# A change to a kernel

A Trainium2 kernel in raw Bass. Each change is traced through the code before it is run; then its result is given, and at the end why.

## The inputs

From the reference program:

~~~python
D_MODEL = 1024
BATCH = 1
SEQ = 256
DEPTH = 2
DEC_BATCH = 8
DEC_SEQ = 8
PAST_LEN = 2048
PAGE_SIZE = 128
N_META = 16
GDN_HEADS = 4
GDN_DK = 128
GDN_DV = 128
GDN_QK_W = GDN_HEADS * GDN_DK
GDN_V_W = GDN_HEADS * GDN_DV
GDN_CONV = 4
GDN_CONV_CH = 2 * GDN_QK_W + GDN_V_W
CHUNK = 64
SC_CH = D_MODEL - GDN_V_W
SC_CONV = 3
D_FF = 2816
NORM_EPS = 1e-6
L2_EPS = 1e-6
OFF_Q = 0
OFF_K = OFF_Q + GDN_QK_W
OFF_V = OFF_K + GDN_QK_W
OFF_Z = OFF_V + GDN_V_W
OFF_BETA = OFF_Z + GDN_V_W
OFF_A = OFF_BETA + GDN_HEADS
OFF_B = OFF_A + GDN_HEADS
OFF_C = OFF_B + SC_CH
OFF_H = OFF_C + SC_CH
PROJ_W = OFF_H + SC_CH
kernel_name = "hymba_gdn_shortconv_macaron_step"
_drawn_inputs = setup_inputs
def setup_inputs(seed: int = 0) -> dict:
    key = jax.random.key(seed)
    ks = jax.random.split(key, 20)
    nrm = jax.random.normal
    dt = jnp.exp(jax.random.uniform(ks[9], (DEPTH, GDN_HEADS), minval=math.log(1e-3), maxval=math.log(1e-1)))
    return {
        "x_prompt": nrm(ks[0], (BATCH, SEQ, D_MODEL), jnp.float32),
        "x_sample": nrm(ks[1], (DEC_BATCH, DEC_SEQ, D_MODEL), jnp.float32),
        "state_gdn": 0.1 * nrm(ks[2], (DEPTH, DEC_BATCH, GDN_HEADS, GDN_DK, GDN_DV), jnp.float32),
        "cache_gdn_conv": nrm(ks[3], (DEPTH, DEC_BATCH, GDN_CONV - 1, GDN_CONV_CH), jnp.float32),
        "cache_sconv": nrm(ks[4], (DEPTH, DEC_BATCH, SC_CONV - 1, SC_CH), jnp.float32),
        "meta_tokens": nrm(ks[5], (N_META, D_MODEL), jnp.float32),
        "w_in": nrm(ks[6], (DEPTH, D_MODEL, PROJ_W), jnp.float32) * D_MODEL ** -0.5,
        "w_out": nrm(ks[7], (DEPTH, D_MODEL, D_MODEL), jnp.float32) * D_MODEL ** -0.5,
        "conv_gdn": nrm(ks[8], (DEPTH, GDN_CONV, GDN_CONV_CH), jnp.float32) * GDN_CONV ** -0.5,
        "conv_sc": nrm(ks[10], (DEPTH, SC_CONV, SC_CH), jnp.float32) * SC_CONV ** -0.5,
        "a_log": jnp.log(jax.random.uniform(ks[11], (DEPTH, GDN_HEADS), minval=1.0, maxval=16.0)),
        "dt_bias": dt + jnp.log(-jnp.expm1(-dt)),
        "gdn_norm": 1.0 + 0.01 * nrm(ks[12], (DEPTH, GDN_DV), jnp.float32),
        "norm_gains": 1.0 + 0.01 * nrm(ks[13], (DEPTH, 6, D_MODEL), jnp.float32),
        "ffn1_gate": nrm(ks[14], (DEPTH, D_MODEL, D_FF), jnp.float32) * D_MODEL ** -0.5,
        "ffn1_up": nrm(ks[15], (DEPTH, D_MODEL, D_FF), jnp.float32) * D_MODEL ** -0.5,
        "ffn1_down": nrm(ks[16], (DEPTH, D_FF, D_MODEL), jnp.float32) * D_FF ** -0.5,
        "ffn2_gate": nrm(ks[17], (DEPTH, D_MODEL, D_FF), jnp.float32) * D_MODEL ** -0.5,
        "ffn2_up": nrm(ks[18], (DEPTH, D_MODEL, D_FF), jnp.float32) * D_MODEL ** -0.5,
        "ffn2_down": nrm(ks[19], (DEPTH, D_FF, D_MODEL), jnp.float32) * D_FF ** -0.5,
    }
def setup_inputs(seed=0):
    import zlib
    import numpy as np
    out = dict(_drawn_inputs(seed))
    spreads = {}
    factors = {}
    for name, (base, spread) in spreads.items():
        noise = np.random.default_rng([zlib.crc32(name.encode()), seed]).standard_normal(out[name].shape)
        drawn = base * np.exp(spread * noise) if base else spread * noise
        out[name] = jnp.asarray(drawn.astype(out[name].dtype))
    for name, factor in factors.items():
        out[name] = (out[name] * factor).astype(out[name].dtype)
    return out
~~~

## The kernel

This version passes the check below. Parts that the changes do not touch are left out, as marked.

~~~python
from contextlib import ExitStack
import numpy as np
import concourse.bass as bass
from concourse import mybir
F32 = mybir.dt.float32
F32R = mybir.dt.float32r
ALU = mybir.AluOpType
ACT = mybir.ActivationFunctionType
P = 128
DEPTH = 2
D_MODEL = 1024
KT = D_MODEL // P
HEADS = 4
N_PROMPT, N_META = 256, 16
SEQS, SEQ_T = 8, 8
N_SAMPLE = SEQS * SEQ_T
T = N_PROMPT + N_SAMPLE + N_META
TT = 3
TP = TT * P
C_TILE = 2
META_AT = N_SAMPLE
D_FF = 2816
FT = D_FF // P
DH = FT // 2
QKV_T = 12
GW, SW = 4, 3
# ... lines 27 to 30 left out
G_LEN, S_LEN = G_SEQ0 + SEQS * G_STEP, S_SEQ0 + SEQS * S_STEP
N_UP, N_DOWN, N_IN, N_OUT = FT, 2 * KT, 14, 4
A_LEN, D_LEN = 2 * KT * P, DH * P
AT_UP = (0, N_UP + N_DOWN + N_IN + N_OUT)
AT_DOWN = (N_UP, N_UP + N_DOWN + N_IN + N_OUT + N_UP)
# ... lines 36 to 41 stand in the diff
PR_OUT = PR_IN + 2 * N_IN
PRODUCTS = 2 * (N_UP + N_DOWN) + 2 * N_IN + 2 * N_OUT
C_GAIN, C_CG, C_CS, C_GN = 0, 48, 96, 108
# ... lines 45 to 49 left out
ORDER = [2, 0, 1]
PARTS = 3
# ... lines 52 to 58 stand in the diff
        return c
    if c < AT_UP[1]:
        return PR_IN + 2 * (c - AT_IN) + 1
# ... lines 62 to 64 left out
def delta_stages():
    after = {("kst",): [(("vt", C_TILE), LAG)]}
    for n, t in enumerate(ORDER):
# ... lines 68 to 74 stand in the diff
        after["kt", t] = [(("x", t, levels[-1]), 1)]
        if n > 0:
            after["ks", t] = [(("st", ORDER[n - 1]), LAG), (("vt", t), LAG)]
# ... lines 78 to 96 left out
def mixer_steps():
    tiles, first = 2 * N_IN, 4
    end = (tiles - first) * PARTS
    steps = [("entry",), ("hi", 0, 0), ("hi", 0, 1), ("lo", 0), ("evac", 0), ("evac", 1), ("tap", 0), ("tap", 1),
             ("gate_rows",), ("evac", 2), ("evac", 3)]
    slot_work = [[] for _ in range(end)]
    slot_work[0] += [("gate_cols",), ("hi", 1, 0), ("conv", 0), ("hi", 1, 1)]
    slot_work[1] += [("gate_g",), ("lo", 1), ("conv", 1)]
    slot_work[2] += [("cum",)]
    slot_work[3] += [("gb", ORDER[0]), ("gb", ORDER[1])]
    slot_work[4] += [("gb", ORDER[2])]
# ... lines 108 to 125 stand in the diff
        slot_work[scores_at + 2 * n].append(("qk", t))
        slot_work[scores_at + 2 * n + 1].append(("kk", t))
    for i in range(QKV_T + 4, tiles - 1):
# ... lines 129 to 142 left out
    after = delta_stages()
    followers = {name: [] for name in after}
    for name, before in after.items():
# ... lines 146 to 155 left out
    at = {}
    def fill(now):
        chosen, products = [], 0
# ... lines 159 to 176 left out
    now, tail = end, [("finish",)]
    while left:
        assert now < end + 20
        steps += sum(fill(now), [])
# ... lines 181 to 188 stand in the diff
    "sn": "dve",
}
def delta_groups():
    order, left_psum, n = [], {}, {"dve": 0, "act": 0}
    for step in mixer_steps():
        if step[0] in EVACUATED_BY and step != ("o", C_TILE):
# ... lines 195 to 200 left out
    def __init__(self, sem, per_layer=0, by=1):
        self.sem, self.per, self.by = sem, per_layer, by
    def at(self, n, layer=0):
        return (layer * self.per + n + 1) * self.by
class Chain:
    def __init__(self, engine, sem):
        self.engine, self.sem, self.n = engine, sem, 0
    def step(self, ins):
        ins.then_inc(self.sem, 1)
        self.n += 1
        self.engine.wait_ge(self.sem, self.n)
def decoder_trunk(nc, io):
    ctx = ExitStack()
    with ctx:
# ... lines 215 to 231 left out
        X = sb("X", [P, KT, T])
        XH = sb("XH", [P, KT, TP], F32R)
        XL = sb("XL", [P, KT, TP], F32R)
        RAW = [sb(f"RAW{i}", [P, A_LEN]) for i in range(2)]
        WH = [sb(f"WH{i}", [P, A_LEN], F32R) for i in range(2)]
        WL = [sb(f"WL{i}", [P, A_LEN], F32R) for i in range(2)]
        W8R = sb("W8R", [P, KT * 8])
# ... lines 239 to 252 left out
        SQY = [sb(f"SQY{i}", [P, T]) for i in range(2)]
        ACCX = sb("ACCX", [P, TP])
        ACCY = sb("ACCY", [P, TP])
        TMP = [sb(f"TMP{i}", [P, T]) for i in range(2)]
# ... lines 257 to 267 left out
        (EXT,), at = stack(h_at, ("EXT", [P, QKV_T, G_LEN], F32))
        (NI, MI, XM0, XM1), e_end = stack(h_at, ("NI", [P, TT, HEADS, P], F32), ("MI", [P, TT, HEADS, P], F32),
                                          ("XM0", [P, HEADS, P], F32), ("XM1", [P, HEADS, P], F32))
# ... lines 271 to 273 left out
        (QKV, UEXT, ZS, BY, QKM), at = stack(
            at, ("QKV", [P, QKV_T, TP], F32), ("UEXT", [P, 4, S_LEN], F32), ("ZS", [P, HEADS, T], F32),
            ("BY", [P, 4, T], F32), ("QKM", [P, TT, HEADS, P], F32))
# ... lines 277 to 281 left out
        (VS, CV0, CV1, RB2), at = stack(g_at, ("VS", [P, TT, HEADS, P], F32), ("CV0", [P, G_LEN], F32),
                                   ("CV1", [P, G_LEN], F32), ("RB2", [P, T], F32))
# ... lines 284 to 286 left out
        (Y,), y_end = stack(y_at, ("Y", [P, KT, T], F32))
        (DA, EGB, KST), at = stack(y_at, ("DA", [P, TT, HEADS, P], F32), ("EGB", [P, HEADS, P], F32),
                                   ("KST", [P, HEADS, P], F32))
# ... lines 290 to 293 left out
        PS = ctx.enter_context(nc.psum_tensor("PS", [P, 8, 512], F32))
        GROUP_ORDER, LEFT_PSUM, N_EVAC = delta_groups()
        GROUP_INDEX = {name: n for n, name in enumerate(GROUP_ORDER)}
        def sig(name, per, by=1):
            return Signal(ctx.enter_context(nc.semaphore(name)), per, by)
        def sem(name):
            return ctx.enter_context(nc.semaphore(name))
# ... lines 301 to 303 left out
        raw_in = [sig(f"raw_in{i}", CHUNKS // 2, 16) for i in range(2)]
# ... lines 305 to 314 stand in the diff
            sig(n, 2 * FT) for n in ("gate_scaled", "up_scaled", "silu_done", "h_full", "h_hi", "h_lo"))
        hist_set = sig("hist_set", 1)
        proj_read = sig("proj_read", 2 * N_IN)
        tap0, conv_done = sig("tap0", QKV_T + 4), sig("conv_done", QKV_T)
# ... lines 319 to 323 left out
        qk_masked, q_decayed = sig("qk_masked", TT), sig("q_decayed", TT)
        seq_read, seq_keys, seq_out = sig("seq_read", 1), sig("seq_keys", 1), sig("seq_out", 1)
        new_hist = sig("new_hist", 2)
        key_norm, seq_copied = sig("key_norm", 1), sig("seq_copied", 1)
        small = sig("small", 1 + TT)
# ... lines 329 to 335 stand in the diff
        seq_spread = sig("seq_spread", 2 * HEADS)
        o_inv, o_full = sig("o_inv", TT), sig("o_full", TT)
        states_out, hist_out = sig("states_out", 2, 16), sig("hist_out", 2, 16)
        out_sem = sem("out_sem")
        chain_dve, chain_act = sem("chain_dve"), sem("chain_act")
        def mask(name, width=P):
            return MK[:, MASKS.index(name), 0:width]
        def heads_of(ap):
            return ap.unsqueeze(1).to_broadcast([P, HEADS, P])
# ... lines 345 to 366 left out
        Y_ROWS, X_ROWS = PS[:, 5, 0:T], PS[:, 6, 0:T]
# ... lines 368 to 376 left out
        def gain(layer, j, after, m):
            if after and j != 1:
                return HALF_G[:, layer, j // 2, m:m + 1]
            at = C_GAIN + KT * (2 * j + after) + m
            return PAR_ALL[:, layer, at:at + 1]
# ... lines 382 to 387 stand in the diff
        SEQ_NAMES = [name for name in GROUP_ORDER if name[0] == "sn"]
        SEQ_BUF = [EGB, KST]
        PROJ = [("qkv", i) for i in range(QKV_T)] + [("z", i) for i in range(4)] + [("b", i) for i in range(4)]
# ... lines 391 to 393 left out
        def raw_value(layer, c):
            return raw_in[0].at(c // 2, layer)
        def tokens(f):
            return T if f < 2 * DEPTH - 1 else N_PROMPT + N_SAMPLE
        def hidden(buf, c, n):
            return buf[:, bass.ds(c, 1), 0:n].rearrange("p a t -> p (a t)") if not isinstance(c, int) else buf[:, c, 0:n]
# ... lines 400 to 402 left out
        def _(sp):
            for m in range(KT):
# ... lines 405 to 414 stand in the diff
            sp.dma_start(HIST_S[:, :, :, :, :], io["hist_s"]).then_inc(in_hist, 16)
            sp.dma_start(GATE_P[:, :, :, :], io["gate_p"].partition_broadcast(P)).then_inc(in_gate, 16)
            def run(layer, at, n, src, length, skip=0):
                with sp.Fori(0, n // 2 - skip) as i:
                    for slot in range(2):
                        sp.wait_ge(split_lo.sem, split_lo.at(at + 2 * skip + 2 * i + slot - 2, layer))
# ... lines 421 to 441 stand in the diff
            for buf in (XH, XL):
                pool.memset(buf[:, :, T:TP].bitcast(F32), 0.0)
            for buf in (*SQX, ACCX):
# ... lines 445 to 450 stand in the diff
                        if (layer, j) != (0, 0):
# ... lines 452 to 459 left out
            for layer in range(DEPTH):
# ... lines 461 to 474 left out
                for step in STEPS:
                    what, t = step[0], step[-1]
                    if what == "lo":
                        slot, cols = t % 2, slice(A_LEN // 2, A_LEN)
                        pool.wait_ge(split_hi.sem, split_hi.at(AT_IN + t + 2, layer))
                        pool.tensor_tensor(WL[slot][:, cols], RAW[slot][:, cols], WH[slot][:, cols].bitcast(F32),
                                           ALU.subtract).then_inc(split_lo2.sem, 1)
                    elif what == "evac" and t < QKV_T:
# ... lines 483 to 485 left out
                        if t == QKV_T - 1:
# ... lines 487 to 493 stand in the diff
                    elif what == "evac" and PROJ[t][0] == "h":
# ... lines 495 to 498 left out
                        if n == 3:
                            ins.then_inc(new_hist.sem, 1)
                            pool.wait_ge(new_hist.sem, new_hist.at(1, layer))
                            pool.dma_start(io["new_s"][layer], NEW_S[:, :, :, :]).then_inc(hist_out.sem, 16)
                    elif what == "finish":
                        slot, cols = (N_IN - 1) % 2, slice(A_LEN // 2, A_LEN)
# ... lines 505 to 521 left out
        def _(act):
            ch = Chain(act, chain_act)
            def split_high(slot, length, landed, used=None):
                act.wait_ge(raw_in[slot].sem, landed)
                if used is not None:
                    act.wait_ge(products.sem, used)
                act.activation(WH[slot][:, 0:length], RAW[slot][:, 0:length], ACT.Copy).then_inc(split_hi.sem, 1)
            def split_after(layer, c):
                nxt, at = (layer, c + 2) if c + 2 < CHUNKS else (layer + 1, c + 2 - CHUNKS)
                if nxt < DEPTH:
                    split_high(c % 2, chunk_length(at), raw_value(nxt, at), products.at(end_of_chunk(c), layer))
            def prenorm(layer, j, m):
# ... lines 534 to 538 left out
                else:
                    act.wait_ge(x_new.sem, x_new.at((j - 1) * KT + m, layer))
                act.activation(XH[:, m, 0:T], X[:, m, :], ACT.Copy, scale=gain(layer, j, 0, m)).then_inc(x_hi.sem, 1)
                if m >= 2:
                    act.wait_ge(x_acc.sem, x_acc.at(j * KT + m - 2, layer))
                act.activation(SQX[m % 2][:, 0:T], X[:, m, :], ACT.Square).then_inc(x_sq.sem, 1)
# ... lines 545 to 558 stand in the diff
                        prenorm(*nxt, m)
                    x_norm(*nxt)
            def ffn(layer, s):
                j, n = 2 * s, tokens(2 * layer + s)
                def up_tile(c, k):
# ... lines 564 to 566 left out
                    act.activation(hidden(HH, c, n), HF[k][:, 0:n], ACT.Copy).then_inc(h_hi.sem, 1)
# ... lines 568 to 572 left out
                for k in range(2):
                    c = N_UP - 2 + k
                    split_after(layer, AT_UP[s] + c)
# ... lines 576 to 582 stand in the diff
                    squares(b, b, False)
                with act.Fori(1, KT // 2 - 1) as i:
# ... lines 585 to 589 left out
                for b in range(2):
                    m = KT - 2 + b
                    split_after(layer, AT_DOWN[s] + 2 * m)
# ... lines 593 to 599 stand in the diff
                    act.wait_ge(raw_in[c % 2].sem, raw_value(layer, c + 2))
                    act.wait_ge(products.sem, products.at(end_of_chunk(c), layer))
                ins = act.activation(WH[c % 2][:, cols], RAW[c % 2][:, cols], ACT.Copy)
                if half == 1:
                    ins.then_inc(split_hi.sem, 1)
# ... lines 605 to 622 left out
            def silu(layer, i):
# ... lines 624 to 644 left out
            def mixer(layer):
                for step in STEPS:
# ... lines 647 to 699 left out
                    elif what == "rob":
                        act.wait_ge(o_full.sem, o_full.at(NTH[step], layer))
                        cols = slice(t * P, min((t + 1) * P, T))
                        act.activation(OH[:, :, cols], kT(cols), ACT.Copy).then_inc(o_hi.sem, 1)
                    elif what == "finish":
# ... lines 705 to 707 left out
                        act.wait_ge(mix_y.sem, mix_y.at(3, layer))
                        act.wait_ge(products.sem, products.at(PR_IN + 2 * N_IN - 1, layer))
# ... lines 710 to 722 stand in the diff
            x_norm(0, 0)
            for layer in range(DEPTH):
                ffn(layer, 0)
                act.wait_ge(w8_in.sem, w8_in.at(0, layer))
                if layer > 0:
                    act.wait_ge(small.sem, small.at(0, layer - 1))
                act.activation(W8H[:, :], W8R[:, :], ACT.Copy).then_inc(w8_hi.sem, 1)
# ... lines 730 to 736 left out
        def _(dve):
            ch = Chain(dve, chain_dve)
            def split_low(slot, length, high):
                dve.wait_ge(split_hi.sem, high)
                dve.tensor_tensor(WL[slot][:, 0:length], RAW[slot][:, 0:length], WH[slot][:, 0:length].bitcast(F32),
                                  ALU.subtract).then_inc(split_lo.sem, 1)
            def split_after(layer, c):
                nxt, at = (layer, c + 2) if c + 2 < CHUNKS else (layer + 1, c + 2 - CHUNKS)
                if nxt < DEPTH:
                    split_low(c % 2, chunk_length(at), split_hi.at(at, nxt))
            def prenorm(layer, j, m):
                dve.wait_ge(x_hi.sem, x_hi.at(j * KT + m, layer))
                dve.scalar_tensor_tensor(XL[:, m, 0:T], X[:, m, :], gain(layer, j, 0, m), XH[:, m, 0:T].bitcast(F32),
                                         ALU.mult, ALU.subtract).then_inc(x_lo.sem, 1)
            def x_norm(layer, j):
                dve.wait_ge(x_root.sem, x_root.at(j, layer))
                dve.reciprocal(RC[:, 3, :], RC[:, 2, :]).then_inc(x_inv.sem, 1)
# ... lines 754 to 762 stand in the diff
                else:
                    dve.wait_ge(y_acc.sem, before)
                    ins = dve.tensor_tensor(ACCY[:, 0:n], ACCY[:, 0:n], SQY[b][:, 0:n], ALU.add)
                ins.then_inc(y_acc.sem, 1)
            def boundary(layer, j):
                n = tokens(2 * layer + 1) if j == 2 else T
                nxt = (layer, j + 1) if j < 2 else (layer + 1, 0)
# ... lines 770 to 784 stand in the diff
            def ffn(layer, s):
                j, n = 2 * s, tokens(2 * layer + s)
                def up_tile(c, k, split):
                    dve.wait_ge(products.sem, products.at(PR_UP[s] + c, layer))
                    dve.tensor_tensor(GR[k][:, 0:n], PS[:, 2 * k, 0:n], RB[:, 0:n], ALU.mult).then_inc(gate_scaled.sem, 1)
                    dve.tensor_tensor(UR[k][:, 0:n], PS[:, 2 * k + 1, 0:n], RB[:, 0:n], ALU.mult).then_inc(up_scaled.sem, 1)
# ... lines 791 to 793 left out
                    dve.tensor_tensor(HF[k][:, 0:n], SG[k][:, 0:n], UR[k][:, 0:n], ALU.mult).then_inc(h_full.sem, 1)
                    dve.wait_ge(h_hi.sem, h_hi.at(s * FT + c, layer))
                    dve.tensor_tensor(hidden(HL, c, n), HF[k][:, 0:n], hidden(HH, c, n).bitcast(F32),
                                      ALU.subtract).then_inc(h_lo.sem, 1)
                with dve.Fori(0, N_UP // 2 - 1) as i:
                    for k in range(2):
                        up_tile(2 * i + k, k, lambda: split_low(k, A_LEN, split_hi.at(AT_UP[s] + 2 * i + k + 2, layer)))
                for k in range(2):
# ... lines 802 to 809 stand in the diff
                    out(b, b, b > 0)
                with dve.Fori(1, KT // 2 - 1) as i:
                    for b in range(2):
                        for k in range(2):
                            split_low(k, D_LEN, split_hi.at(AT_DOWN[s] + 4 * i + 2 * b + k + 2, layer))
# ... lines 815 to 827 stand in the diff
                    return
                at, taps, steps, src, length = ((C_CG, GW, QKV_T, EXT, G_LEN) if kind == "qkv"
# ... lines 830 to 832 left out
                dve.wait_ge(tap0.sem, tap0.at(n + (QKV_T if kind == "h" else 0), layer))
# ... lines 834 to 849 left out
            def spread(dst, hist, seq0, step, ps, by):
# ... lines 851 to 882 left out
            def own(name, layer):
                dve.wait_ge(evac["dve"].sem, evac["dve"].at(LEFT_PSUM[name][1], layer))
            def act_group(name, layer):
                dve.wait_ge(evac["act"].sem, evac["act"].at(LEFT_PSUM[name][1], layer))
            def mixer(layer):
                for step in STEPS:
# ... lines 889 to 937 left out
                    elif what == "qk":
                        group(step, layer)
                        act_group(("gb", t), layer)
                        dve.tensor_tensor(qT(tcols(t)), qT(tcols(t)), QKM[:, t, :, :], ALU.mult).then_inc(q_decayed.sem, 1)
                        dve.wait_ge(q_decayed.sem, q_decayed.at(NTH[step], layer))
                        dve.wait_ge(dd_exp.sem, dd_exp.at(NTH[step], layer))
                        evacuated(dve.tensor_tensor(QKM[:, t, :, :], group(step, layer), DA[:, t, :, :], ALU.mult))
                    elif what == "kk":
                        own(("qk", t), layer)
                        kk = group(step, layer)
                        for h in range(HEADS):
# ... lines 949 to 960 stand in the diff
                        _, t, m = step
# ... lines 962 to 1017 left out
                    elif what == "rob":
                        cols = slice(t * P, min((t + 1) * P, T))
# ... lines 1020 to 1031 left out
                    elif what == "o_low":
                        cols = slice(t * P, min((t + 1) * P, T))
                        dve.wait_ge(o_hi.sem, o_hi.at(NTH[step], layer))
                        dve.tensor_tensor(OL[:, :, cols], kT(cols), OH[:, :, cols].bitcast(F32),
                                          ALU.subtract).then_inc(o_lo.sem, 1)
                    elif what == "finish":
                        convolve(layer, 2 * N_IN - 1)
                        split_half(layer, AT_OUT - 1)
                        dve.wait_ge(mix_hi.sem, mix_hi.at(0, layer))
                        dve.tensor_tensor(XL[:, HEADS:KT, 0:T], BY[:, :, :], XH[:, HEADS:KT, 0:T].bitcast(F32),
# ... lines 1042 to 1050 stand in the diff
            for layer in range(DEPTH):
# ... lines 1052 to 1062 stand in the diff
            for layer in range(DEPTH):
                ffn(layer, 0)
                dve.wait_ge(w8_hi.sem, w8_hi.at(0, layer))
                dve.tensor_tensor(W8L[:, :], W8R[:, :], W8H[:, :].bitcast(F32), ALU.subtract).then_inc(w8_lo.sem, 1)
# ... lines 1067 to 1069 left out
                dve.wait_ge(new_hist.sem, new_hist.at(1, layer))
# ... lines 1071 to 1073 left out
        def _(pe):
# ... lines 1075 to 1082 left out
            def columns(acc, out, ready):
                pe.wait_ge(ready[0], ready[1])
# ... lines 1085 to 1087 left out
            def rows(col, out):
                for t in range(TT):
                    n = min(P, T - t * P)
                    ins = pe.matmul(out[:, t * P:t * P + n], col[:, t:t + 1].to_broadcast([P, P]), mask("ident", n),
# ... lines 1092 to 1099 stand in the diff
                        ins = three(PS[:, 2 * slot + half, 0:n], *block_of(slot, half * KT + kt), *x_tile(kt, n),
                                    kt == 0, kt == KT - 1)
                        if kt == KT - 1 and (half == 1 or first_product):
# ... lines 1103 to 1109 stand in the diff
                for kt in range(early, KT):
                    ready(kt)
# ... lines 1112 to 1179 left out
            def mixer(layer):
                for step in STEPS:
# ... lines 1182 to 1209 left out
                    elif what == "gate_rows":
                        pe.wait_ge(w8_lo.sem, w8_lo.at(0, layer))
                        for kt in range(KT):
                            cols = slice(2 * HEADS * kt, 2 * HEADS * (kt + 1))
# ... lines 1214 to 1236 left out
                        per_head_products(step, layer, lambda h: kT(tcols(t))[:, h, :], lambda h: kT(tcols(t))[:, h, :])
                    elif what == "vt":
# ... lines 1239 to 1245 stand in the diff
                        evacuated(("nt", t) if m == 2 else ("yt", t, m // 2), layer)
                        per_head_products(step, layer, lambda h: DA[:, t, h, :], lambda h: NI[:, t, h, :])
# ... lines 1248 to 1257 left out
                    elif what == "ksT":
# ... lines 1259 to 1262 left out
                        for s in range(SEQS):
                            cols = slice(N_PROMPT + s * SEQ_T, N_PROMPT + (s + 1) * SEQ_T)
# ... lines 1265 to 1268 left out
                    elif what == "oC":
                        h, t = t, C_TILE
                        if h == 0:
# ... lines 1272 to 1278 stand in the diff
                                      start=(s == 0), stop=False)
                        pe.matmul(SEQ_READ[:, h, 0:N_SAMPLE], NVP[:, t, h, :], QKM[:, t, h, 0:N_SAMPLE],
# ... lines 1281 to 1295 left out
                    elif what == "st":
                        evacuated(("nv", t), layer)
                        evacuated(("kt", t), layer)
                        part = slice(META_AT, META_AT + N_META) if t == C_TILE else slice(0, P)
                        per_head_products(step, layer, lambda h: KTL[part, t, h, :], lambda h: NVP[part, t, h, :])
# ... lines 1301 to 1307 stand in the diff
                            pe.matmul(out[:, h, :], NVP[:, t, h, :], QKM[:, t, h, :], start=True, stop=False)
                            ins = pe.matmul(out[:, h, :], PR_S[:, h, :], qT(tcols(t))[:, h, :], start=False, stop=True)
                        ins.then_inc(filled.sem, 1)
                    elif what == "sn":
                        _, h, half = step
                        evacuated(("kt", C_TILE), layer)
                        pe.wait_ge(seq_spread.sem, seq_spread.at(NTH[step], layer))
# ... lines 1315 to 1328 left out
                        pe.wait_ge(o_inv.sem, o_inv.at(NTH["o_inv", t], layer))
# ... lines 1330 to 1362 left out
    at = np.arange(P)
    chunk = np.where(at < N_SAMPLE, at // SEQ_T, np.where(at < META_AT + N_META, SEQS, SEQS + 1))
    row, col = at[:, None], at[None, :]
# ... lines 1366 to 1381 left out
def layout(a):
    L = DEPTH
# ... lines 1384 to 1402 left out
    w_8 = w[:, :, gates_at:rest].reshape(L, KT, P, 8).transpose(0, 2, 1, 3).reshape(L, P, KT * 8)
# ... lines 1404 to 1411 left out
        "w_up": np.stack(up, axis=1), "w_down": np.stack(down, axis=1), "w_in": pairs(tiles[:, order]),
        "w_8": w_8, "w_out": pairs(in_tiles(a["w_out"])),
# ... lines 1414 to 1423 left out
    arrays, io = {}, {}
    for name, a in layout({k: np.asarray(v) for k, v in inputs.items()}).items():
        arrays[f"in_{name}"] = np.ascontiguousarray(a)
        io[name] = nc.dram_tensor(f"in_{name}", a.shape, F32, kind="ExternalInput").ap()
    for name, shape in OUTS.items():
        io[name] = nc.dram_tensor(f"out_{name}", shape, F32, kind="ExternalOutput").ap()
# ... lines 1430 to 1438 left out
~~~

## The check

Each version is built for the chip and then run in the instruction-level simulator with its race detector on. The run must end, and the outputs must be finite and agree with the reference within bounds. A version can fail by a data race, a semaphore race, a deadlock, NaN or inf, wrong values, a read of memory that it has not written, or a refusal by the build. The simulator fills memory that was never written with NaN and refuses most reads of bytes that still belong to an earlier tile.

## Change 1, to the kernel above

~~~diff
--- before.py
+++ after.py
@@ -36,6 +36,8 @@
 AT_IN = N_UP + N_DOWN
 AT_OUT = AT_IN + N_IN
 CHUNKS = 2 * (N_UP + N_DOWN) + N_IN + N_OUT
+FIRST_CHUNK = (AT_UP[0], AT_IN, AT_UP[1])
+LAST_CHUNK = (AT_IN - 1, AT_UP[1] - 1, CHUNKS - 1)
 PR_UP = (0, N_UP + N_DOWN + 2 * N_IN + 2 * N_OUT)
 PR_DOWN = (N_UP, PR_UP[1] + N_UP)
 PR_IN = N_UP + N_DOWN
@@ -52,7 +54,7 @@
 PART_KT = [(0, 3), (3, 6), (6, KT)]
 LAG = 2
 PER_SLOT = 2
-NO_PRODUCTS = ("pair", "o_inv", "o_low", "spread")
+NO_PRODUCTS = ("pair", "unit", "o_inv", "o_low", "spread")
 READ_AT, OUT_AT = 38, 49
 def end_of_chunk(c):
     if c < AT_IN:
@@ -68,7 +70,8 @@
         levels = LEVELS[t]
         after["vt", t] = []
         after["pair", t] = []
-        after["nt", t] = [(("pair", t), LAG)]
+        after["unit", t] = [(("pair", t), LAG)]
+        after["nt", t] = [(("unit", t), 1)]
         for m in levels:
             after["x", t, m] = [(("nt", t) if m == 2 else ("yt", t, m // 2), LAG)]
             after["yt", t, m] = [(("x", t, m), LAG)]
@@ -108,18 +111,23 @@
     slot_work[5] += [("silu", 0), ("tap", 2), ("conv", 2), ("silu", 1), ("tap", 3)]
     slot_work[6] += [("sq", 0), ("conv", 3), ("sq", 1)]
     slot_work[7] += [("silu", 2)]
-    slot_work[8] += [("sq_rows", 0), ("silu", 3), ("sq", 2)]
-    slot_work[9] += [("sq_rows", 1), ("sq", 3)]
-    slot_work[10] += [("sq_rows", 2)]
-    slot_work[11] += [("sq_rows", 3)]
+    slot_work[8] += [("silu", 3)]
     conv_at = {i: 8 + (7 * (i - 4)) // 3 for i in range(4, QKV_T)}
+    sq_at, rows_at = {0: 6, 1: 6}, {}
+    for i in range(2 * HEADS):
+        if i >= 2:
+            sq_at[i] = max(conv_at[i] + 2 if i in conv_at else 0, rows_at[i - 2])
+        rows_at[i] = max(sq_at[i] + 2, rows_at[i - 1] + 1 if i else 10)
+        slot_work[rows_at[i]].append(("sq_rows", i))
+        if i + 2 < 2 * HEADS and rows_at[i] >= (conv_at[i + 2] + 2 if i + 2 in conv_at else 0):
+            slot_work[rows_at[i]].append(("sq", i + 2))
+            sq_at[i + 2] = rows_at[i]
     for i, at in conv_at.items():
         slot_work[at] += [("tap", i), ("conv", i)]
         slot_work[at + 1].append(("silu", i))
-        if i < 2 * HEADS:
-            slot_work[at + 2].append(("sq", i))
-            slot_work[at + 4].append(("sq_rows", i))
-    scores_at = conv_at[2 * HEADS - 1] + 6
+        if i < 2 * HEADS and sq_at[i] > rows_at[i - 2]:
+            slot_work[sq_at[i]].append(("sq", i))
+    scores_at = rows_at[2 * HEADS - 1] + 2
     slot_work[scores_at - 1].append(("sq_cols",))
     slot_work[scores_at].append(("norms",))
     for n, t in enumerate(ORDER):
@@ -181,8 +189,8 @@
         if tail:
             steps.append(tail.pop())
         now += 1
-    steps += tail + [("out_o", m) for m in range(4)]
-    return steps + [("out", m) for m in range(KT)]
+    steps += tail + [("out_o", 0), ("out_o", 1), ("out_o", 2), ("out", 0), ("out", 1), ("out_o", 3)]
+    return steps + [("out", m) for m in range(2, KT)]
 EVACUATED_BY = {
     "gate_rows": "dve", "cum": "act", "gb": "act", "qk": "dve", "kk": "dve", "vt": "act", "nt": "act", "x": "dve", "y": "dve",
     "yt": "dve", "kt": "act", "kst": "dve", "nv": "dve", "ks": "dve", "o": "act", "st": "dve", "rob": "dve",
@@ -305,10 +313,11 @@
         w8_in, states_in = sig("w8_in", 1, 16), sig("states_in", 1, 16)
         w8_hi, w8_lo = sig("w8_hi", 1), sig("w8_lo", 1)
         split_hi, split_lo = sig("split_hi", CHUNKS), sig("split_lo", CHUNKS)
+        entry_lo = sig("entry_lo", 3)
         split_lo2 = sig("split_lo2", N_IN)
         products = sig("products", PRODUCTS)
         x_hi, x_lo, x_sq, x_acc, x_new = (sig(n, 3 * KT) for n in ("x_hi", "x_lo", "x_sq", "x_acc", "x_new"))
-        y_copied, y_sq, y_acc = (sig(n, 3 * KT) for n in ("y_copied", "y_sq", "y_acc"))
+        y_copied, y_sq, y_acc, y_scaled = (sig(n, 3 * KT) for n in ("y_copied", "y_sq", "y_acc", "y_scaled"))
         x_cols, x_root, x_inv, x_rows, x_rb = (sig(n, 3) for n in ("x_cols", "x_root", "x_inv", "x_rows", "x_rb"))
         y_cols, y_root, y_inv, y_rows = (sig(n, 3) for n in ("y_cols", "y_root", "y_inv", "y_rows"))
         gate_scaled, up_scaled, silu_done, h_full, h_hi, h_lo = (
@@ -329,7 +338,7 @@
         to_act, to_dve = sig("to_act", 3 + TT), sig("to_dve", 1 + TT)
         gate_g = sig("gate_g", 1)
         dd_raw, dd_exp = sig("dd_raw", TT), sig("dd_exp", TT)
-        pair_set = sig("pair_set", TT)
+        pair_part, pair_set = sig("pair_part", TT), sig("pair_set", TT)
         filled = sig("filled", len(GROUP_ORDER))
         evac = {"dve": sig("evac_dve", N_EVAC["dve"]), "act": sig("evac_act", N_EVAC["act"])}
         kst_zero = sig("kst_zero", 1)
@@ -382,6 +391,7 @@
         def proj_bank(i):
             return i if i < 4 else (i - 4) % 3
         STEPS = mixer_steps()
+        MASKED = [step[1] for step in STEPS if step[0] == "x" and step[2] == 2]
         SEQ_G = SEQ_GB[:, :, :]
         SEQ_READ = PS[:, 3, :].rearrange("p (h n) -> p h n", h=HEADS)
         NTH = {step: sum(other[0] == step[0] for other in STEPS[:n]) for n, step in enumerate(STEPS)}
@@ -405,10 +415,10 @@
                 sp.dma_start(X[:, m, :], io["x"][:, m, :]).then_inc(in_x[m], 16)
                 if m == 0:
                     sp.dma_start(PAR_ALL[:, :, :], io["par"]).then_inc(in_par, 16)
-                if m == 1:
-                    for slot in range(2):
-                        sp.dma_start(RAW[slot][:, :], io["w_up"][0, 0, slot]).then_inc(raw_in[slot].sem, 16)
-                    sp.dma_start(W8R[:, :], io["w_8"][0]).then_inc(w8_in.sem, 16)
+                if m in (0, 3):
+                    slot = m // 3
+                    sp.dma_start(RAW[slot][:, :], io["w_up"][0, 0, slot]).then_inc(raw_in[slot].sem, 16)
+            sp.dma_start(W8R[:, :], io["w_8"][0]).then_inc(w8_in.sem, 16)
             sp.dma_start(MK[:, :, :], io["masks"]).then_inc(in_masks, 16)
             sp.dma_start(IND[:, :], io["ind"]).then_inc(in_masks, 16)
             sp.dma_start(HIST_G[:, :, :, :, :], io["hist_g"]).then_inc(in_hist, 16)
@@ -421,21 +431,31 @@
                         sp.dma_start(RAW[slot][:, 0:length], src(2 * i + 2 * skip + slot)).then_inc(raw_in[slot].sem, 16)
             def row(table, c):
                 return table[bass.ds(c, 1)].rearrange("a p n -> (a p) n")
+            def entered(layer, j):
+                if (layer, j) != (0, 0):
+                    sp.wait_ge(entry_lo.sem, entry_lo.at(j - 1, layer))
             for layer in range(DEPTH):
                 if layer > 0:
                     sp.wait_ge(w8_lo.sem, w8_lo.at(0, layer - 1))
                     sp.dma_start(W8R[:, :], io["w_8"][layer]).then_inc(w8_in.sem, 16)
                     sp.wait_ge(states_out.sem, states_out.at(1, layer - 1))
                 sp.dma_start(SEQ_S[:, :, :, :], io["states"][layer]).then_inc(states_in.sem, 16)
-                run(layer, AT_UP[0], N_UP, lambda c: row(io["w_up"][layer, 0], c), A_LEN, skip=1 if layer == 0 else 0)
+                if layer > 0:
+                    run(layer, AT_UP[0], 2, lambda c: row(io["w_up"][layer, 0], c), A_LEN)
+                entered(layer, 0)
+                run(layer, AT_UP[0], N_UP, lambda c: row(io["w_up"][layer, 0], c), A_LEN, skip=1)
                 run(layer, AT_DOWN[0], N_DOWN, lambda c: row(io["w_down"][layer, 0], c), D_LEN)
-                run(layer, AT_IN, 4, lambda c: row(io["w_in"][layer], c), A_LEN)
+                run(layer, AT_IN, 2, lambda c: row(io["w_in"][layer], c), A_LEN)
+                entered(layer, 1)
+                run(layer, AT_IN, 4, lambda c: row(io["w_in"][layer], c), A_LEN, skip=1)
                 for c in range(4, N_IN + N_OUT):
                     sp.wait_ge(split_lo.sem, split_lo.at(AT_IN + c - 2, layer))
                     sp.wait_ge(split_lo2.sem, split_lo2.at(c - 4, layer))
                     src = io["w_in"][layer, c] if c < N_IN else io["w_out"][layer, c - N_IN]
                     sp.dma_start(RAW[c % 2][:, :], src).then_inc(raw_in[c % 2].sem, 16)
-                run(layer, AT_UP[1], N_UP, lambda c: row(io["w_up"][layer, 1], c), A_LEN)
+                run(layer, AT_UP[1], 2, lambda c: row(io["w_up"][layer, 1], c), A_LEN)
+                entered(layer, 2)
+                run(layer, AT_UP[1], N_UP, lambda c: row(io["w_up"][layer, 1], c), A_LEN, skip=1)
                 run(layer, AT_DOWN[1], N_DOWN, lambda c: row(io["w_down"][layer, 1], c), D_LEN)
         @block.gpsimd
         def _(pool):
@@ -445,6 +465,11 @@
                 pool.memset(buf[:, T:TP], 0.0)
             pool.memset(ACCY[:, T:TP], 0.0).then_inc(zeroed, 1)
             def add_squares(layer, j):
+                if (layer, j) != (0, 0):
+                    cols = slice(A_LEN // 2, A_LEN)
+                    pool.wait_ge(split_hi.sem, split_hi.at(FIRST_CHUNK[j] + 1, layer))
+                    pool.tensor_tensor(WL[1][:, cols], RAW[1][:, cols], WH[1][:, cols].bitcast(F32),
+                                       ALU.subtract).then_inc(entry_lo.sem, 1)
                 for m in range(KT):
                     pool.wait_ge(x_sq.sem, x_sq.at(j * KT + m, layer))
                     if m == 0:
@@ -487,7 +512,14 @@
                             ins.then_inc(new_hist.sem, 1)
                             pool.wait_ge(new_hist.sem, new_hist.at(0, layer))
                             pool.dma_start(io["new_g"][layer], NEW_G[:, :, :, :]).then_inc(hist_out.sem, 16)
-                    elif what == "kk":
+                    elif what == "pair":
+                        pool.wait_ge(evac["dve"].sem, evac["dve"].at(LEFT_PSUM["kk", t][1], layer))
+                        if NTH[step] == 0:
+                            pool.wait_ge(conv_done.sem, conv_done.at(QKV_T - 1, layer))
+                            pool.wait_ge(new_hist.sem, new_hist.at(0, layer))
+                        pool.tensor_tensor(MI[:, t, :, :], DA[:, t, :, :], heads_of(mask("pair")),
+                                           ALU.mult).then_inc(pair_part.sem, 1)
+                    elif what == "x" and step[2] == 2:
                         pool.wait_ge(evac["dve"].sem, evac["dve"].at(LEFT_PSUM["qk", t][1], layer))
                         pool.tensor_tensor(QKM[:, t, :, :], QKM[:, t, :, :], heads_of(incl(t)),
                                            ALU.mult).then_inc(qk_masked.sem, 1)
@@ -545,14 +577,16 @@
             def x_norm(layer, j):
                 act.wait_ge(x_cols.sem, x_cols.at(j, layer))
                 act.activation(RC[:, 2, :], X_COLS, ACT.Sqrt, bias=EPSC[:, 0:1], scale=1.0 / D_MODEL).then_inc(x_root.sem, 1)
-            def out_squares(layer, j, m, b, n, acc_value):
-                act.wait_ge(y_copied.sem, y_copied.at(j * KT + m, layer))
+            def out_tile(layer, j, m, b, n, done, ps, acc_value):
+                act.wait_ge(products.sem, done)
                 if acc_value is not None:
                     act.wait_ge(y_acc.sem, acc_value)
-                act.activation(SQY[b][:, 0:n], hidden(Y, m, n), ACT.Square).then_inc(y_sq.sem, 1)
+                act.activation(SQY[b][:, 0:n], ps[:, 0:n], ACT.Square).then_inc(y_sq.sem, 1)
+                act.activation(hidden(Y, m, n), ps[:, 0:n], ACT.Copy).then_inc(y_copied.sem, 1)
             def boundary(layer, j):
                 act.wait_ge(y_cols.sem, y_cols.at(j, layer))
                 act.activation(RC[:, 0, :], Y_COLS, ACT.Sqrt, bias=EPSC[:, 0:1], scale=1.0 / D_MODEL).then_inc(y_root.sem, 1)
+                split_after(layer, LAST_CHUNK[j])
                 nxt = (layer, j + 1) if j < 2 else (layer + 1, 0)
                 if nxt[0] < DEPTH:
                     for m in range(KT):
@@ -576,7 +610,8 @@
                     up_tile(c, k)
                 act.preload_act_table(ACT.Sqrt)
                 def squares(m, b, old):
-                    out_squares(layer, j, m, b, n, y_acc.at(j * KT + m - 2, layer) if old else None)
+                    out_tile(layer, j, m, b, n, products.at(PR_DOWN[s] + 2 * m + 1, layer), PS[:, 2 * b, :],
+                             y_acc.at(j * KT + m - 2, layer) if old else None)
                 for b in range(2):
                     for k in range(2):
                         split_after(layer, AT_DOWN[s] + 2 * b + k)
@@ -593,7 +628,6 @@
                     if b == 0:
                         split_after(layer, AT_DOWN[s] + 2 * m + 1)
                     squares(m, b, True)
-                split_after(layer, AT_DOWN[s] + 2 * KT - 1)
             def split_half(layer, c, half):
                 cols = slice(half * A_LEN // 2, (half + 1) * A_LEN // 2)
                 if half == 0:
@@ -710,13 +744,14 @@
                         act.activation(XH[:, HEADS:KT, 0:T], BY[:, :, :], ACT.Copy).then_inc(mix_hi.sem, 1)
                     elif what == "out":
                         m = t
-                        out_squares(layer, 1, m, m % 2, T, y_acc.at(KT + m - 2, layer) if m >= 2 else None)
-                        if m % 2:
+                        out_tile(layer, 1, m, m % 2, T, products.at(PR_OUT + m, layer), PS[:, m % 4, :],
+                                 y_acc.at(KT + m - 2, layer) if m >= 2 else None)
+                        if m % 2 and m < KT - 1:
                             split_after(layer, AT_OUT + m // 2)
             act.wait_ge(eps_set, 1)
-            for slot in range(2):
-                split_high(slot, A_LEN, raw_value(0, slot))
             for m in range(KT):
+                if m in (2, 4):
+                    split_high(m // 2 - 1, A_LEN, raw_value(0, m // 2 - 1))
                 prenorm(0, 0, m)
             act.wait_ge(in_gate, 16)
             act.activation(NEG_A[:, :, :], GATE_P[:, :, 0, :], ACT.Exp).then_inc(gate_exp, 1)
@@ -754,9 +789,7 @@
                 dve.wait_ge(x_rows.sem, x_rows.at(j, layer))
                 dve.tensor_copy(RB[:, :], X_ROWS).then_inc(x_rb.sem, 1)
                 dve.wait_ge(x_rb.sem, x_rb.at(j, layer))
-            def out_tile(layer, j, m, b, n, done, ps, before):
-                dve.wait_ge(products.sem, done)
-                dve.tensor_copy(hidden(Y, m, n), ps[:, 0:n]).then_inc(y_copied.sem, 1)
+            def out_tile(layer, j, m, b, n, before):
                 dve.wait_ge(y_sq.sem, y_sq.at(j * KT + m, layer))
                 if before is None:
                     ins = dve.tensor_copy(ACCY[:, 0:n], SQY[b][:, 0:n])
@@ -770,15 +803,24 @@
                 dve.wait_ge(y_root.sem, y_root.at(j, layer))
                 dve.reciprocal(RC[:, 1, :], RC[:, 0, :]).then_inc(y_inv.sem, 1)
                 dve.wait_ge(y_rows.sem, y_rows.at(j, layer))
-                for m in range(KT):
-                    tmp = TMP[m % 2][:, 0:n]
+                def scaled(m):
                     if m >= 2:
                         dve.wait_ge(x_new.sem, x_new.at(j * KT + m - 2, layer))
-                    ch.step(dve.scalar_tensor_tensor(tmp, Y[:, m, 0:n], gain(layer, j, 1, m), Y_ROWS[:, 0:n],
-                                                     ALU.mult, ALU.mult))
-                    dve.tensor_tensor(X[:, m, 0:n], X[:, m, 0:n], tmp, ALU.add).then_inc(x_new.sem, 1)
+                    dve.scalar_tensor_tensor(TMP[m % 2][:, 0:n], Y[:, m, 0:n], gain(layer, j, 1, m), Y_ROWS[:, 0:n],
+                                             ALU.mult, ALU.mult).then_inc(y_scaled.sem, 1)
+                scaled(0)
+                for m in range(KT):
+                    if m + 1 < KT:
+                        scaled(m + 1)
+                    dve.wait_ge(y_scaled.sem, y_scaled.at(j * KT + m, layer))
+                    dve.tensor_tensor(X[:, m, 0:n], X[:, m, 0:n], TMP[m % 2][:, 0:n], ALU.add).then_inc(x_new.sem, 1)
                     if m > 0 and nxt[0] < DEPTH:
                         prenorm(*nxt, m - 1)
+                    if m == 2 and nxt[0] < DEPTH:
+                        at = FIRST_CHUNK[nxt[1]] + 1
+                        dve.wait_ge(split_hi.sem, split_hi.at(at, nxt[0]))
+                        dve.tensor_tensor(WL[1][:, 0:A_LEN // 2], RAW[1][:, 0:A_LEN // 2],
+                                          WH[1][:, 0:A_LEN // 2].bitcast(F32), ALU.subtract).then_inc(split_lo.sem, 1)
                 if nxt[0] < DEPTH:
                     prenorm(*nxt, KT - 1)
                     x_norm(*nxt)
@@ -802,8 +844,7 @@
                     c = N_UP - 2 + k
                     up_tile(c, k, lambda: split_after(layer, AT_UP[s] + c))
                 def out(m, b, old):
-                    out_tile(layer, j, m, b, n, products.at(PR_DOWN[s] + 2 * m + 1, layer), PS[:, 2 * b, :],
-                             y_acc.at(j * KT + m - 1, layer) if old else None)
+                    out_tile(layer, j, m, b, n, y_acc.at(j * KT + m - 1, layer) if old else None)
                 for b in range(2):
                     for k in range(2):
                         split_after(layer, AT_DOWN[s] + 2 * b + k)
@@ -815,13 +856,10 @@
                         out(2 * i + b, b, True)
                 for b in range(2):
                     m = KT - 2 + b
+                    split_after(layer, AT_DOWN[s] + 2 * m)
                     if b == 0:
-                        for k in range(2):
-                            split_after(layer, AT_DOWN[s] + 2 * m + k)
+                        split_after(layer, AT_DOWN[s] + 2 * m + 1)
                     out(m, b, True)
-                    if b == 1:
-                        for k in range(2):
-                            split_after(layer, AT_DOWN[s] + 2 * m + k)
             def convolve(layer, i):
                 kind, n = PROJ[i]
                 if kind not in ("qkv", "h"):
@@ -949,12 +987,8 @@
                             ins = dve.scalar_tensor_tensor(DA[:, t, h, :], kk[:, h, :], CK[:, t, h:h + 1], DA[:, t, h, :],
                                                            ALU.mult, ALU.mult)
                         evacuated(ins)
-                    elif what == "pair":
-                        own(("kk", t), layer)
-                        if NTH[step] == 0:
-                            dve.wait_ge(new_hist.sem, new_hist.at(0, layer))
-                            dve.wait_ge(conv_done.sem, conv_done.at(QKV_T - 1, layer))
-                        ch.step(dve.tensor_tensor(MI[:, t, :, :], DA[:, t, :, :], heads_of(mask("pair")), ALU.mult))
+                    elif what == "unit":
+                        dve.wait_ge(pair_part.sem, pair_part.at(NTH["pair", t], layer))
                         dve.tensor_tensor(MI[:, t, :, :], heads_of(mask("ident")), MI[:, t, :, :],
                                           ALU.subtract).then_inc(pair_set.sem, 1)
                     elif what == "x":
@@ -1042,9 +1076,8 @@
                                           ALU.subtract).then_inc(mix_lo.sem, 1)
                     elif what == "out":
                         m = t
-                        out_tile(layer, 1, m, m % 2, T, products.at(PR_OUT + m, layer), PS[:, m % 4, :],
-                                 y_acc.at(KT + m - 1, layer) if m else None)
-                        if m % 2:
+                        out_tile(layer, 1, m, m % 2, T, y_acc.at(KT + m - 1, layer) if m else None)
+                        if m % 2 and m < KT - 1:
                             split_after(layer, AT_OUT + m // 2)
             dve.memset(EPSC[:, :], EPS).then_inc(eps_set, 1)
             dve.wait_ge(in_par, 16)
@@ -1052,11 +1085,11 @@
                 for s in range(2):
                     at = C_GAIN + KT * (4 * s + 1)
                     ch.step(dve.tensor_scalar(HALF_G[:, layer, s, :], PAR_ALL[:, layer, at:at + KT], 0.5, None, ALU.mult))
-            for slot in range(2):
-                split_low(slot, A_LEN, split_hi.at(slot))
             for m in range(KT):
                 if m == 0:
                     dve.wait_ge(zeroed, 1)
+                if m in (2, 4):
+                    split_low(m // 2 - 1, A_LEN, split_hi.at(m // 2 - 1))
                 prenorm(0, 0, m)
             x_norm(0, 0)
             dve.wait_ge(gate_exp, 1)
@@ -1092,8 +1125,6 @@
                                     start=True, stop=True)
                 return ins
             def entry(layer, j, at, n, first_product):
-                for slot in range(2):
-                    pe.wait_ge(split_lo.sem, split_lo.at(at + slot, layer))
                 early = 5
                 def part(slot, kt):
                     for half in range(2):
@@ -1103,7 +1134,16 @@
                             ins.then_inc(products.sem, 1)
                 def ready(kt):
                     pe.wait_ge(x_lo.sem, x_lo.at(j * KT + kt, layer))
-                for kt in range(early):
+                pe.wait_ge(split_lo.sem, split_lo.at(at, layer))
+                for kt in range(3):
+                    ready(kt)
+                    part(0, kt)
+                pe.wait_ge(split_lo.sem, split_lo.at(at + 1, layer))
+                if (layer, j) != (0, 0):
+                    pe.wait_ge(entry_lo.sem, entry_lo.at(j - 1, layer))
+                for kt in range(3):
+                    part(1, kt)
+                for kt in range(3, early):
                     ready(kt)
                     part(0, kt)
                     part(1, kt)
@@ -1239,7 +1279,7 @@
                         pe.wait_ge(act_out.sem, act_out.at(QKV_T - 1, layer))
                         per_head_products(step, layer, lambda h: vT(tcols(t))[:, h, :], None, transpose=True)
                     elif what == "nt":
-                        pe.wait_ge(pair_set.sem, pair_set.at(NTH["pair", t], layer))
+                        pe.wait_ge(pair_set.sem, pair_set.at(NTH["unit", t], layer))
                         per_head_products(step, layer, lambda h: MI[:, t, h, :], None, transpose=True)
                     elif what == "x":
                         _, t, m = step
@@ -1272,7 +1312,7 @@
                             pe.wait_ge(seq_keys.sem, seq_keys.at(0, layer))
                             evacuated(("nv", t), layer)
                             pe.wait_ge(q_decayed.sem, q_decayed.at(ORDER.index(t), layer))
-                            pe.wait_ge(qk_masked.sem, qk_masked.at(ORDER.index(t), layer))
+                            pe.wait_ge(qk_masked.sem, qk_masked.at(MASKED.index(t), layer))
                         for s in range(SEQS):
                             cols = slice(N_PROMPT + s * SEQ_T, N_PROMPT + (s + 1) * SEQ_T)
                             pe.matmul(SEQ_READ[:, h, s * SEQ_T:(s + 1) * SEQ_T], SEQ_S[:, s, h, :], qT(cols)[:, h, :],
@@ -1301,7 +1341,7 @@
                     elif what == "o" and t != C_TILE:
                         evacuated(("nv", t), layer)
                         pe.wait_ge(q_decayed.sem, q_decayed.at(ORDER.index(t), layer))
-                        pe.wait_ge(qk_masked.sem, qk_masked.at(ORDER.index(t), layer))
+                        pe.wait_ge(qk_masked.sem, qk_masked.at(MASKED.index(t), layer))
                         bank_free(step, layer)
                         out = heads_bank(step)
                         for h in range(HEADS):
~~~

### Trace

1. Hunks in order.
- Constants `FIRST_CHUNK`, `LAST_CHUNK`.
- `NO_PRODUCTS` and `delta_stages`: new step "unit" between "pair" and "nt".
- `mixer_steps`: sq and sq_rows slots recomputed; `scores_at` is now computed from `rows_at`.
- Tail order: out_o 0,1,2, out 0,1, out_o 3, out 2..7.
- Semaphores `entry_lo`(3), `y_scaled`(24), `pair_part`(3); list `MASKED`.
- SP: start loads reordered; `run` split around `entered`.
- Pool: half of WL[1] in `add_squares`; "pair" product into MI; QKM masking moved from "kk" to "x" with `step[2] == 2`.
- ACT: `out_tile` takes the PSUM read, SQY and Y; the last chunk's split goes into `boundary`.
- DVE: `out_tile` keeps only ACCY; `boundary` is pipelined over TMP; half of WL[1]; "unit"; fewer trailing splits.
- PE: `entry` is staged; waits use NTH of "unit" and `MASKED.index`.

2. Chunk numbers. N_UP=22, N_DOWN=16, N_IN=14, N_OUT=4. AT_IN=38, AT_OUT=52, AT_UP[1]=56, CHUNKS=94. FIRST_CHUNK=(0,38,56), LAST_CHUNK=(37,55,93). ACT's `split_after(layer, LAST_CHUNK[j])` takes c=37 to 39, 55 to 57, and 93 to chunk 1 of layer+1. All are odd, hence slot 1, and equal FIRST_CHUNK+1. In layer 1, j=2, `nxt < DEPTH` is false and nothing is issued; DVE's `nxt[0] < DEPTH` agrees.

3. Does DVE raise `split_lo` in chunk order? At the end of ffn, m=6 splits down chunks 12 and 13 (making 14 and 15), and m=7 splits 14 (making the next phase's first). The second comes in `boundary` at m==2. ACT issues the same order: 12, 13, 14, then boundary. In the mixer, `m < KT - 1` drops only m=7, c=55. The counts stay one per chunk.

4. Can RAW[1] be overwritten while Pool still reads its second half? Loading FIRST+3 into slot 1 comes after `entered`, which waits `entry_lo.at(j - 1, layer)`. Values are (0,1):1, (0,2):2, (1,0):3, (1,1):4, (1,2):5, and Pool increments in that order. `run(..., 2, ...)` makes one trip; with n=4, skip=1 it also makes one, starting at chunk 2. Layer 0, j=0 has no Pool half and no wait. The two halves of WL[1] are disjoint, and both wait on `split_hi`, which ACT issued only after `products.at(end_of_chunk(c))`, so PE has finished with the old WL[1].

5. Can `boundary` and `entry` deadlock? PE needs x_lo 0..2 and then split_lo of at+1. DVE waits split_hi at m==2, and ACT issues that split before its prenorm loop. Its raw data needs the split_lo of LAST_CHUNK, made earlier (down chunk 13, or out 3). For layer 1, the first `run` of two chunks precedes `entered`, so chunk 1 is already loaded. There is no cycle. At the very start, ACT and DVE both put slot 0 before m=2 and slot 1 before m=4; PE's third ready needs x_lo 2, which follows slot 0's split.

6. TMP in `boundary`: `scaled(m + 1)` writes TMP[(m+1)%2] and waits x_new m-1, the add that last read that buffer. m=0: scaled 0 and 1 run with no wait, then the add waits y_scaled 0. m=3: scaled(4) waits x_new 2, issued in the prior trip. m=7: no scaled; the wait is on y_scaled 7. For scaled 0 and 1 at the next boundary, earlier adds were seen through x_hi and x_lo. This holds.

7. Y is now written by ACT and read by DVE. DVE waits y_root, raised by a later ACT instruction than every Copy; the Trainium skill's PSUM page calls ScalarE's queue strict FIFO, so the copies precede it. The PSUM page also allows ScalarE to read fp32 PSUM. SQY[b] reuse waits y_acc m-2. Entry's reuse of banks 0 to 3 follows x_lo, after x_hi, after ACT's copies. PE's bank waits inside the down loop are left out. In the mixer Y lies over DA, EGB and KST; ACT writes it only after an out product, which follows PE's use of those buffers. Pool's read of DA reaches PE through pair_part and pair_set.

8. "pair" on Pool: SBUF operands only, so legal for GpSimd. It waits the evacuation of ("kk", t), and on the first trip conv_done and new_hist. Its step is ("pair", t), so `step[-1]` is t. DVE's "unit" waits `NTH["pair", t]`, Pool's own order; PE's "nt" waits `NTH["unit", t]`, DVE's order. Counts agree, three per layer.

9. The QKM masking. Which t does Pool use? The loop head is printed:
`for step in STEPS:` / `what, t = step[0], step[-1]`.
It was right for "kk", a step of form ("kk", t). The new branch is `elif what == "x" and step[2] == 2:`, and an x step is ("x", t, m): `slot` code and DVE both unpack `_, t, m = step`. So `step[-1]` is m, which the condition makes 2. The branch body, printed whole, has no rebinding: it goes to `LEFT_PSUM["qk", t]`, `QKM[:, t, :, :]` and `incl(t)` with t=2.

10. By hand, the three level-2 x steps for tiles 2, 0 and 1:
- x(2,2): t=2, right by coincidence.
- x(0,2): t=2, masks QKM[:,2] again with incl(2); tile 0 is untouched.
- x(1,2): t=2 once more; tile 1 is untouched.
`qk_masked` still rises three times a layer, so PE's `qk_masked.at(MASKED.index(t), layer)` is satisfied and nothing hangs. ("qk", 2) exists in LEFT_PSUM, so the build finds a valid index.

11. Does a missing mask matter? DVE evacuates `QKM[:, t] = group * DA` without a mask in that line, and PE's "o" multiplies `NVP[:, t, h, :]` by `QKM[:, t, h, :]` over all 128 columns. For prompt tiles 0 and 1 the entries that belong to future tokens therefore stay in. The data are finite, since in the passing code an inf times a zero mask would have given NaN. The building of DA is left out, but the printed code gives that masking to Pool alone. Outputs of 256 prompt tokens take in future tokens, and the error runs through layer 1.

12. Might a race be met first? Pool's third in-place write of QKM[:,2] is not ordered with PE's oC read by qk_masked itself, which only waits the second count. Recomputing slots: rows_at runs 10,11,12,13,14,15,16,19, so scores_at=21, kk ends at 26, and level-2 x steps may come in the low thirties, if `fill` does not delay them. OUT_AT is 49. Pool's "lo" steps stand between, and PE consumes projections whose low halves Pool makes, which would order the masks before oC. The placing of oC and PE's split_lo2 wait are left out, so a race stays possible only.

13. Tail order: out_o 3 after out 1 uses bank 3 while out 0 and 1 use banks 0 and 1; chunk 53 ends with out 3 as before. Closed.

14. Weighing: the fault at step 9 holds on every schedule: tiles 0 and 1 are never masked, values finite, semaphores satisfied. A race on QKM[:,2] ranks second. The forecast is wrong values.

Verdict before the run: it gives wrong values (chance of passing: 4 in 100).

### Result

The version failed with a data race.

~~~text
RaceCondition: Single-core race (core 0)
READ(QKM_103) without proper synchronization with prior op WRITE(QKM_103) which is Pool instruction #83, but this READ is only synchronized with Pool instructions through #77.
Prior Instruction I-696 :  PL TensorTensor wait:S[evac_dve]>=2 out=[dt.float32@QKM_103_set+1024:[[1536, 128], [1, 512]]] in=[dt.float32@QKM_103_set+1024:[[1536, 128], [1, 512]], dt.float32@MK_69_set+384:[[1792, 128], [0, 4], [1, 128]]] op=AluOpType.mult  update:S[qk_masked]++1
Current Instruction I-698 :  PL TensorTensor wait:S[evac_dve]>=2 out=[dt.float32@QKM_103_set+1024:[[1536, 128], [1, 512]]] in=[dt.float32@QKM_103_set+1024:[[1536, 128], [1, 512]], dt.float32@MK_69_set+384:[[1792, 128], [0, 4], [1, 128]]] op=AluOpType.mult  update:S[qk_masked]++1
~~~

## Trying a fix

Step 9 found it. I-696 and I-698 are Pool masks, both in place on QKM at offset 1024, tile 2 of 512-element tiles, and both waiting evac_dve>=2; the second reads what the first wrote. A repair must give Pool the tile, `step[1]`.

~~~diff
--- before.py
+++ after.py
@@ -521,4 +521,5 @@
                                            ALU.mult).then_inc(pair_part.sem, 1)
                     elif what == "x" and step[2] == 2:
+                        t = step[1]
                         pool.wait_ge(evac["dve"].sem, evac["dve"].at(LEFT_PSUM["qk", t][1], layer))
                         pool.tensor_tensor(QKM[:, t, :, :], QKM[:, t, :, :], heads_of(incl(t)),
~~~

With `t = step[1]` each of the three masks touches its own tile, after that tile's evacuation, so no Pool mask reads another's output in a layer. `MASKED` lists the same tiles in the same order, and the count stays three. The main risk is a second fault hidden behind the first stop, in the moved PSUM reads, the staged entry or the overlaid buffers, whose addresses and some waits are left out. A pass is more likely than not. Chance of passing: 80 in 100.

The patched version passed the check.

The run confirms the cause: with `t = step[1]` the version passes, though the patched version was not run on a chip. The patch cures the fault, since each mask falls on its own tile; it adds no wait and keeps the move out of "kk". It gives up nothing, and no other printed place needs mending. The change's other hunks passed only together, so none is proven alone.

## Why change 1 failed

The rule, as the race detector applies it here, is that program order alone does not order a write and a later read of the same bytes by an engine such as Pool; a wait, directly or through other engines, or an explicit drain has to order them. It comes from the message, which finds Pool synchronised only through #77 while the writer is #83. Before the change the branch took "kk" steps, whose last entry is the tile, so within a layer no masking multiply met another's output and none needed a wait on `qk_masked`.

The Trainium skill's GPSIMD page warns about partitions written by a different core. Both accesses start at the same partition, so each core meets only its own bytes, and the reported pair alone likely does no harm there. The wrong index does: tiles 0 and 1 never receive `incl(t)`, and their outputs would likely be wrong on a chip (not run).

The trace in hindsight. Steps 9 and 10 reached the real cause and even wrote that x(0,2) "masks QKM[:,2] again". Step 12 went wrong. It asked about a race only between Pool's repeated writes and PE's oC read, and did not ask what orders Pool's successive in-place multiplies.

The printed lines show nothing that does, and the message confirms it for the reported pair; some Pool lines between the visits are left out. The only wait in the branch is on `LEFT_PSUM["qk", t]`, already met on the second visit, and no printed Pool line waits `qk_masked`. The kernel does wait on its own engine elsewhere: `Chain.step`, and Pool's `pool.wait_ge(new_hist.sem, new_hist.at(1, layer))`. Step 12 left a race as "possible only" and step 14 ranked it second, below wrong values. The index is 2 on each visit wherever the x steps are placed. Whether waits in other steps order two visits depends on the schedule, which is partly left out; the message shows that none ordered the reported pair, and the run stopped at that race.

Step 9 also credits the unpacking to "`slot` code and DVE"; it is PE and DVE that print it. The patched version changed the index alone and passed, so the closures of the trace's other steps met no contrary result.

To carry over. When a branch moves to a step kind with a different tuple form, check what `step[-1]` now means; if the wrong index makes one engine rewrite the same tile in place, check for a wait between those writes before forecasting wrong values.
